# A change to a kernel

A Trainium2 kernel in Tile. Each change is traced through the code before it is run; then its result is given, and at the end why.

## The inputs

From the reference program:

~~~python
D_MODEL = 2048
BATCH = 1
SEQ = 256
DEPTH = 2
D_MIX = D_MODEL
DIFF_WIDTH = D_MIX // 2
DIFF_HEAD_DIM = 128
DIFF_V_DIM = 2 * DIFF_HEAD_DIM
DIFF_HEADS = DIFF_WIDTH // DIFF_V_DIM
MLA_V = 128
MLA_HEADS = (D_MIX - DIFF_WIDTH) // MLA_V
MLA_NOPE = 128
MLA_ROPE = 64
Q_LORA = D_MODEL // 4
KV_LORA = D_MODEL // 8
D_FF = 4 * D_MODEL
NUM_BUCKETS = 32
MAX_DISTANCE = 128
ROPE_THETA = 10000.0
Q_BLOCK = 128
EPS = 1e-6
DIFF_Q_COLS = DIFF_HEADS * 2 * DIFF_HEAD_DIM
DIFF_K_COLS = DIFF_HEADS * 2 * DIFF_HEAD_DIM
DIFF_V_COLS = DIFF_HEADS * DIFF_V_DIM
OFF_DQ = 0
OFF_DK = OFF_DQ + DIFF_Q_COLS
OFF_DV = OFF_DK + DIFF_K_COLS
OFF_CQ = OFF_DV + DIFF_V_COLS
OFF_CKV = OFF_CQ + Q_LORA
OFF_KR = OFF_CKV + KV_LORA
IN_COLS = OFF_KR + MLA_ROPE
kernel_name = "hybrid_diffattn_mla_encoder"
_drawn_inputs = setup_inputs
def setup_inputs(seed: int = 0) -> dict:
    key = jax.random.key(seed)
    ks = jax.random.split(key, 24)
    f32 = jnp.float32
    def nrm(k, shape, scale):
        return jax.random.normal(k, shape, f32) * scale
    x = jax.random.normal(ks[0], (BATCH, SEQ, D_MODEL), f32)
    c = jax.random.normal(ks[1], (BATCH, D_MODEL), f32)
    offset = jax.random.randint(ks[2], (BATCH,), 0, 1024, dtype=jnp.int32)
    positions = (offset[:, None] + jnp.arange(SEQ, dtype=jnp.int32)[None, :]).astype(jnp.int32)
    return {
        "x": x,
        "c": c,
        "positions": positions,
        "rel_bias_table": nrm(ks[3], (NUM_BUCKETS, DIFF_HEADS), 0.5),
        "w_ada": nrm(ks[4], (DEPTH, D_MODEL, 6 * D_MODEL), D_MODEL ** -0.5),
        "b_ada": nrm(ks[5], (DEPTH, 6 * D_MODEL), 0.02),
        "w_in": nrm(ks[6], (DEPTH, D_MODEL, IN_COLS), D_MODEL ** -0.5),
        "diff_lambda_q1": nrm(ks[7], (DEPTH, DIFF_HEAD_DIM), 0.1),
        "diff_lambda_k1": nrm(ks[8], (DEPTH, DIFF_HEAD_DIM), 0.1),
        "diff_lambda_q2": nrm(ks[9], (DEPTH, DIFF_HEAD_DIM), 0.1),
        "diff_lambda_k2": nrm(ks[10], (DEPTH, DIFF_HEAD_DIM), 0.1),
        "diff_subln_g": 1.0 + nrm(ks[11], (DEPTH, DIFF_V_DIM), 0.02),
        "q_norm_g": 1.0 + nrm(ks[12], (DEPTH, Q_LORA), 0.02),
        "w_uq": nrm(ks[13], (DEPTH, Q_LORA, MLA_HEADS * (MLA_NOPE + MLA_ROPE)), Q_LORA ** -0.5),
        "kv_norm_g": 1.0 + nrm(ks[14], (DEPTH, KV_LORA), 0.02),
        "w_ukv": nrm(ks[15], (DEPTH, KV_LORA, MLA_HEADS * (MLA_NOPE + MLA_V)), KV_LORA ** -0.5),
        "w_o": nrm(ks[16], (DEPTH, D_MIX, D_MODEL), D_MIX ** -0.5),
        "w_mlp_in": nrm(ks[17], (DEPTH, D_MODEL, D_FF), D_MODEL ** -0.5),
        "w_mlp_out": nrm(ks[18], (DEPTH, D_FF, D_MODEL), D_FF ** -0.5),
        "final_norm_g": 1.0 + nrm(ks[19], (D_MODEL,), 0.02),
    }
def setup_inputs(seed=0):
    import zlib
    import numpy as np
    out = dict(_drawn_inputs(seed))
    spreads = {}
    factors = {'diff_lambda_k1': 8.0,
     'diff_lambda_q2': 4.538,
     'diff_subln_g': 7.15,
     'q_norm_g': 8.0,
     'kv_norm_g': 8.0,
     'final_norm_g': 2.942}
    for name, (base, spread) in spreads.items():
        noise = np.random.default_rng([zlib.crc32(name.encode()), seed]).standard_normal(out[name].shape)
        drawn = base * np.exp(spread * noise) if base else spread * noise
        out[name] = __import__('jax').numpy.asarray(drawn.astype(out[name].dtype))
    for name, factor in factors.items():
        out[name] = (out[name] * factor).astype(out[name].dtype)
    return out
~~~

## The kernel

This version passes the check below. Parts that the changes do not touch are left out, as marked.

~~~python
import math
from contextlib import ExitStack
import numpy as np
import concourse.bass as bass
from concourse import mybir
from concourse.masks import make_identity
F32 = mybir.dt.float32
F32R = mybir.dt.float32r
I32 = mybir.dt.int32
AF = mybir.ActivationFunctionType
ALU = mybir.AluOpType
AX = mybir.AxisListType
P = 128
T = 256
D = 2048
NK = D // P
DEPTH = 2
HD = 4
HM = 8
DFF = 8192
NFB = DFF // D
EPS = 1e-6
INV_D = 1.0 / D
BUCKET_FROM = [0, 1, 2, 3, 4, 5, 6, 7, 8, 12, 16, 23, 32, 46, 64, 91, 129]
INV_FREQ = [
# ... lines 26 to 34 left out
C_DELTA = 0
C_PERM = 32
C_CB = 160
C_W2 = 168
C_FREQ = 176
C_SGN = 177
C_ONE = 178
NCONST = 180
V_BADA = 0
V_SUBLN = 192
V_QG = 196
V_KVG = 204
V_LAM = 208
V_T = 216
NVEC = 248
def two_pi_parts():
    parts, rest = [], 2.0 * math.pi
    for _ in range(6):
        e = math.floor(math.log2(rest))
        q = 2.0 ** (e - 5)
        part = math.floor(rest / q) * q
        parts.append(part)
        rest -= part
    parts.append(rest)
    return parts
# ... lines 60 to 81 left out
EARLY = {4: (0, 1), 6: (2,)}
WHOLE = 6
RATE_A0, RATE_V, RATE_A1, RATE_A2, RATE_K, RATE_K1, RATE_M = 1.1, 1.6, 0.5, 0.7, 0.6, 0.0, 0.7
FILL = "0|1|2|3||||rlm"
class Trunk:
    def __init__(self, ctx, tc, io):
        self.nc, self.tc, self.io = tc.nc, tc, io
        pool = lambda name, bufs, **k: ctx.enter_context(tc.tile_pool(name=name, bufs=bufs, **k))
        self.cp = pool("cp", 1)
        self.wp = pool("wp", 4)
# ... lines 92 to 94 left out
        self.pp = pool("pp", 8, space=bass.MemoryType.PSUM)
        self.dp = pool("dp", 1, space=bass.MemoryType.DRAM)
        self.ada_todo, self.ada_here, self.rate, self.credit = [], [], 0.0, 0.0
        self.sums, self.by_act, self.by_dve = [], [], []
# ... lines 99 to 101 left out
    def name(self, s):
        self.n += 1
        return f"{s}_{self.n}"
    def u(self, name, dt=F32):
        return self.up.tile([P, 2, T], dt, tag="u", name=self.name(name))
    def t(self, name, dt=F32):
        return self.tp.tile([P, 2, T], dt, tag="t", name=self.name(name))
    def s(self, name, n=2):
        return self.sp.tile([P, n], F32, tag=f"s{n}", name=self.name(name), bufs=8 if n < P else 1)
    def bank(self, name):
        return self.pp.tile([P, 2, T], F32, tag="b", name=self.name(name))
    def weights(self, src, width=2048, order=None):
        raw = self.raw(src, width)
        half = width // 2
        out = []
        for i in range(2):
            w, ins = self.part(raw, i, half, order and order[1], order and order[0])
            out.append(w)
        self.more_ada(ins)
        return out
    def part(self, raw, i, half, after=None, hi_after=None):
        v = raw[:, i * half : (i + 1) * half]
        hi = self.wp.tile([P, half], F32R, tag="hi", name=self.name("hi"), bufs=4)
        lo = self.wp.tile([P, half], F32R, tag="lo", name=self.name("lo"), bufs=4)
        ins = self.nc.scalar.activation(hi, v, AF.Copy)
        if hi_after is not None:
            self.behind(ins, hi_after)
        ins = self.nc.vector.tensor_tensor(lo, v, hi.bitcast(F32), ALU.subtract)
        if after is not None:
            self.behind(ins, after)
        return (hi, lo), ins
    def more_ada(self, after):
        if self.quiet:
            return
        self.ada_sums(after)
        self.credit += self.rate
        while self.credit >= 1.0 and self.ada_todo:
            self.credit -= 1.0
            self.ada_load()
    def raw(self, src, width):
        raw = self.wp.tile([P, width], F32, tag="raw", name=self.name("raw"), bufs=5)
        self.nc.sync.dma_start(raw, src)
        return raw
    def parts(self, name):
        v = self.u(name, F32R)
        return v[:, 0], v[:, 1], v.rearrange("p a b -> p (a b)")
    def split(self, val, name, wide=False):
        if not wide:
            hi, lo = self.u(name + "h", F32R), self.u(name + "l", F32R)
            self.nc.scalar.activation(hi, val, AF.Copy)
            self.nc.vector.tensor_tensor(lo, val, hi.bitcast(F32), ALU.subtract)
            return [(hi[:, i], lo[:, i]) for i in range(2)]
        out = [self.parts(name) for _ in range(2)]
        for i, (hi, lo, _) in enumerate(out):
            self.nc.scalar.activation(hi, val[:, i], AF.Copy)
            self.nc.vector.tensor_tensor(lo, val[:, i], hi.bitcast(F32), ALU.subtract)
        return out
    def mac(self, ps, w, c, m, x, first, last, shared=False, after=None):
        mm = self.nc.tensor.matmul
        hi, lo = w[0][:, c : c + m], w[1][:, c : c + m]
        ins = mm(ps, hi, x[0], start=first, stop=False, skip_group_check=shared)
        if after is not None:
            self.behind(ins, after)
        mm(ps, hi, x[1], start=False, stop=False, skip_group_check=shared)
        self.last_mac = mm(ps, lo, x[0], start=False, stop=last, skip_group_check=shared)
    def tile_cols(self, ps, src, xs, m=P):
        nk = len(xs)
        w = self.weights(src, nk * m)
        per = nk // 2
        for k in range(nk):
            self.mac(ps, w[k // per], (k % per) * m, m, xs[k], k == 0, k == nk - 1)
    def wides(self, srcs, xs):
        mm = self.nc.tensor.matmul
        nk = len(xs)
        per = nk // 2
        tiles = [(self.bank("ps"), self.weights(src, nk * P)) for src in srcs]
        part = lambda w, k, j: w[k // per][j][:, (k % per) * P : (k % per) * P + P]
        for ps, w in tiles:
            for k, x in enumerate(xs):
                mm(ps.rearrange("p a b -> p (a b)"), part(w, k, 0), x[2], start=k == 0, stop=False)
        for ps, w in tiles:
            for k, x in enumerate(xs):
                mm(ps[:, 0], part(w, k, 1), x[0], start=False, stop=k == nk - 1)
        return [ps for ps, _ in tiles]
    def pair(self, srcs, xs):
        ps = self.bank("ps")
        for j, src in enumerate(srcs):
            self.tile_cols(ps[:, j], src, xs)
        return ps
    def open_banks(self, n):
        return [self.bank("pk") for _ in range(n)]
    def by_k_weights(self, srcs, n, whole, order=None):
        out = []
        for src in srcs:
            half = src.shape[-1] // 2
            if whole:
                w = [self.wp.tile([P, half], F32, tag=tag, name=self.name("w"), bufs=4) for tag in ("hi", "lo")]
                for i in range(2):
                    self.nc.sync.dma_start(w[i], src[:, i * half : (i + 1) * half])
            else:
                w = self.weights(src, 2 * half, order)
            out.append((w, half))
        return out
    def by_k(self, banks, blocks, xs, k0, nk, n=4, whole=None, apart=False):
        for b, (w, half) in enumerate(blocks):
            for i in range(len(w) * half // (n * P)):
# ... lines 208 to 219 left out
    def wide_by_k(self, banks, blocks, xs, k0, nk):
# ... lines 221 to 224 left out
        last = None
        for g in groups:
# ... lines 227 to 240 left out
            last = ins
    def tokens_by_k(self, pss, w, xs, first, last):
        mm = self.nc.tensor.matmul
        for k, (x, (hi, lo)) in enumerate(zip(xs, w)):
            for t in range(2):
                xh, xl = (v[:, t * P : (t + 1) * P] for v in x[:2])
                ps = pss[t].rearrange("p a b -> p (a b)")
                mm(ps, xh, hi, start=first and k == 0, stop=False)
                mm(ps, xh, lo, start=False, stop=False)
                mm(ps, xl, hi, start=False, stop=last and k == len(xs) - 1)
    def rows_by_k(self, pss, w, xs, kq, ts=(0, 1)):
        mm = self.nc.tensor.matmul
        part = lambda i, h: w[i // 2][h][:, i % 2 * 512 : i % 2 * 512 + 512]
        for h in range(2):
            for i in range(4):
                for t in ts:
# ... lines 257 to 262 left out
                    else:
                        self.last_mm = mm(ps, xh[:, c], part(i, 1), start=False, stop=kq == 3 and i == 3)
    def rows(self, src, xs, c, last=False):
        pss = [self.bank("pr") for _ in range(2)]
        for kq in range(2 if last else 4):
            if last and kq == 1:
                self.first_squares()
            self.rows_by_k(pss, self.weights(src[c, kq]), xs, kq)
        if last:
            self.quiet = True
            w = [self.weights(src[c, kq]) for kq in (2, 3)]
            for t in range(2):
                for kq in (2, 3):
                    self.rows_by_k(pss, w[kq - 2], xs, kq, (t,))
        return pss
    def small(self, src, xs, n):
        w = self.weights(src)
        nk = len(xs)
        per = nk // 2
        for j in range(n):
            if j % 2 == 0:
                ps = self.bank("pss")
            for k in range(nk):
                self.mac(ps[:, j % 2], w[k // per], (k % per) * n * P + j * P, P, xs[k], k == 0, k == nk - 1)
            if j % 2:
                yield ps
    def copy(self, ps, name, scale=1.0):
        t = self.u(name)
        self.nc.scalar.activation(t, ps, AF.Copy, scale=scale)
        return t
    def ada_plan(self):
        self.mod, self.macc = {}, {}
        for l in range(DEPTH):
            for g in range(6):
                self.mod[l, g] = self.cp.tile([P, NK], F32, name=f"mod{l}{g}")
                self.macc[l, g] = self.cp.tile([P, NK], F32, name=f"macc{l}{g}")
        for l in range(DEPTH):
            for gs in ((0, 1), (2,), (3, 4), (5,)):
                self.ada_todo += [(l, g, 2 * q + i) for q in range(8) for g in gs for i in range(2)]
        self.ada_todo[1:3] = [(0, 1, 0), (0, 0, 1)]
    def ada_load(self):
        w = self.wp.tile([P, D], F32, tag="raw", name=self.name("ada"), bufs=5)
        l, g, i = self.ada_todo.pop(0)
        self.nc.sync.dma_start(w, self.io["w_ada"][l, NK * g + i])
        self.ada_here.append((w, l, g, i))
    def behind(self, ins, other):
        self.tc.add_manual_dep(
            ins.ins, other.ins.name,
            mybir.DependencyInfo(mybir.DependencyClass.NoSync, mybir.DependencyReason.DATA),
            reason="issue order",
        )
    def ada_sums(self, after=None):
# ... lines 315 to 334 left out
    def ada(self, n):
        self.ada_sums()
        for _ in range(n):
            self.ada_load()
            self.ada_sums()
    def ada_need(self, l, g, i):
        if (l, g, i) in self.ada_todo:
            self.ada(self.ada_todo.index((l, g, i)) + 1)
        if any(x[1:] == (l, g, i) for x in self.ada_here):
            self.ada_sums()
    def setup(self):
        nc, io, cp = self.nc, self.io, self.cp
        self.ada_plan()
        self.cond = cp.tile([P, D], F32, name="cond")
        ck = cp.tile([P, NK], F32, name="ck")
        nc.sync.dma_start(ck, io["ck"])
        self.vec = cp.tile([P, NVEC], F32, name="vec")
        nc.sync.dma_start(self.vec, io["vec"])
        self.eps = cp.tile([P, 1], F32, name="eps")
        nc.gpsimd.memset(self.eps, EPS)
        self.K = cp.tile([P, NCONST], F32, name="K")
        nc.sync.dma_start(self.K, io["consts"])
        self.pos = cp.tile([P, T + 8], I32, name="pos")
        nc.sync.dma_start(self.pos, io["pos"])
        self.ones = cp.tile([P, P], F32, name="ones")
        nc.gpsimd.memset(self.ones, 1.0)
        self.ident = cp.tile([P, P], F32, name="ident")
        make_identity(nc, self.ident)
        xt = [[None, None], [None, None]]
        for h in range(2):
            for t in range(2):
                xt[t][h] = self.wp.tile([P, D // 2], F32, tag=("hi", "lo")[h], name=self.name("xt"), bufs=4)
# ... lines 367 to 380 left out
        self.x = cp.tile([P, NK, T], F32, name="x")
        self.xr = self.x.rearrange("p (a b) c -> p a (b c)", a=2)
        tot = self.sp.tile([P, 2, 2], F32, tag="s22", name="xsq")
# ... lines 384 to 388 left out
        def turn(n, after=None):
            h, p = n // 4, n % 4
            ps = self.bank("px")
            for i in range(2):
                c = (2 * p + i) * P
                for t in range(2):
                    nc.tensor.transpose(ps[:, i, t * P : (t + 1) * P], xt[t][h][:, c : c + P], self.ident)
            k = 8 * h + 2 * p
            ins = nc.scalar.activation(self.x[:, k : k + 2], ps, AF.Copy)
            if after is not None:
                self.behind(ins, after)
        return tot, turn
    def fills(self):
        m = {"l": self.lambdas, "m": self.lambdas_done, "r": self.rope_setup}
        m.update({str(a): lambda a=a: self.bias_part(a) for a in range(4)})
        marks = lambda w: [self.bias_marks(int(c)) for c in w if c.isdigit()]
        return [(lambda w=w: marks(w), lambda w=w: [m[c]() for c in w]) for w in FILL.split("|")]
    def lambdas(self):
        nc = self.nc
        e = self.s("lam_e", 4)
        v = self.vec[:, V_LAM : V_LAM + 8]
        nc.vector.tensor_tensor(v[:, :4], v[:, :4], v[:, 4:], ALU.mult)
        ps = self.bank("pl")[:, 0, :4]
        nc.tensor.matmul(ps, self.ones, v[:, :4], start=True, stop=True)
        nc.scalar.activation(e, ps, AF.Copy)
        nc.scalar.activation(e, e, AF.Exp)
        self.lam_e = e
    def lambdas_done(self):
        nc, e = self.nc, self.lam_e
        self.lam = self.cp.tile([P, 2], F32, name="lam")
        self.gl = self.cp.tile([P, 2, 2], F32, name="gl")
# ... lines 420 to 428 left out
    def bias_setup(self, by_dve, by_act):
        nc, K, pos = self.nc, self.K, self.pos
        n = T + 8
        half = lambda s, dt=F32: self.up.tile([P, 2 * T], dt, tag="u", name=self.name(s))
# ... lines 433 to 447 left out
        self.bias = self.cp.tile([P, HD, 2, T], F32, name="bias")
        self.bias_kept = self.dp.tile([P, HD * 2 * T], F32, name="bias_kept")
        self.row = self.bias.rearrange("p a b c -> p (a b c)")
        self.bt = fh, fl, lh, ll
    def bias_rel(self, a, after=None):
# ... lines 453 to 455 left out
        for t in range(2):
            j = 2 * a + t
            d = self.tp.tile([P, T], F32, tag="t", name=self.name("rt"))
# ... lines 459 to 466 left out
    def bias_marks(self, a):
        nc, K = self.nc, self.K
        half = lambda s, dt=F32: self.up.tile([P, 2 * T], dt, tag="u", name=self.name(s))
# ... lines 470 to 486 left out
        ps = self.bank("pb")
# ... lines 488 to 492 left out
        def out(after):
            for h in range(HD):
                ins = nc.scalar.activation(
                    self.bias[32 * a : 32 * a + 32, h], ps[32 * h : 32 * h + 32], AF.Copy, scale=-1.0
                )
                self.behind(ins, after)
        self.bias_out = out
    def rope_setup(self):
        nc, K, pos = self.nc, self.K, self.pos
        tl = lambda s: self.tp.tile([P, T], F32, tag="t", name=self.name(s))
# ... lines 503 to 508 left out
        src = ang
        for part in two_pi_parts():
# ... lines 511 to 514 left out
        self.cos = self.cp.tile([P, T], F32, name="cos")
        self.sin = self.cp.tile([P, T], F32, name="sin")
# ... lines 517 to 523 left out
    def sumsq(self, acc, val, alone=False):
        nc = self.nc
        if alone:
            for i in range(2):
                t = self.tp.tile([P, T], F32, tag="t", name=self.name("sqa"))
# ... lines 529 to 538 left out
        return acc
    def rstd(self, acc, n, warm=False, after=None):
        nc = self.nc
        bank = self.bank("pn")
        ps, r = bank[:, 0, :2], self.s("rms")
# ... lines 544 to 559 left out
    def spread(self, out, r, tot, n):
        nc = self.nc
        nc.scalar.activation(r, tot, AF.Sqrt, bias=self.eps, scale=1.0 / n)
        ins = nc.vector.reciprocal(r, r)
        for t in range(2):
            self.last_spread = nc.tensor.matmul(
                out[:, t * P : (t + 1) * P], r[:, t : t + 1].broadcast_to([P, P]), self.ident,
                start=True, stop=True, skip_group_check=True,
            )
        return ins
    def warm(self, ps, a, n, after=None):
        for _ in range(n):
            ins = self.nc.tensor.matmul(ps, self.ident, a[:, :P], start=True, stop=True)
            if after is not None:
                self.behind(ins, after)
    def normed(self, r, k, whole):
        t = self.u("hf") if whole else self.t("hf")
        self.last_norm = self.nc.vector.tensor_tensor(
            t, self.x[:, k : k + 2], r.unsqueeze(1).broadcast_to([P, 2, T]), ALU.mult
        )
        return t
    def scaled(self, f, k, sh, sc, whole, between=None):
        nc = self.nc
        out = [self.parts("h") for _ in range(2)]
        for i, (hi, lo, _) in enumerate(out):
# ... lines 585 to 590 left out
        for i, (hi, lo, _) in enumerate(out):
# ... lines 592 to 594 left out
        def lows(after=None):
            for i, (hi, lo, _) in enumerate(out):
                low = nc.vector.tensor_tensor(lo, f[:, i], hi.bitcast(F32), ALU.subtract)
                if after is not None:
                    self.behind(low, after)
        return out, lows, ins
    def modulated(self, x, r, k, sh, sc, after=None, act=None):
        nc = self.nc
        t = self.t("ht")
        out = [self.parts("h") for _ in range(2)]
        for i, (hi, lo, _) in enumerate(out):
# ... lines 606 to 616 left out
    def latent(self, vals, g):
# ... lines 618 to 629 left out
        return out
    def norm_then_by_k(self, l, sh, sc, src):
        nc = self.nc
        end = self.last_mm
        raws = [self.raw(src[0, b], 1536) for b in range(2 - l)]
        parts = [self.part(raws[0], i, 768)[0] for i in range(2)]
# ... lines 636 to 674 left out
    def first_norm_then_by_k(self, acc, src, n, fill, early):
# ... lines 676 to 678 left out
        ps, r, s = self.bank("pn")[:, 1], self.tp.tile([P, T], F32, tag="t", name=self.name("rstd")), self.s("rms")
# ... lines 680 to 686 left out
        sh, sc = self.mod[0, 0], self.mod[0, 1]
        def ready(p):
            k = 2 * p
            t = self.normed(r, k, p < WHOLE)
            self.behind(self.last_norm, self.last_mod)
            for g in (0, 1):
                self.ada_need(0, g, k + 1)
            self.behind(self.sums[-1], self.last_norm)
            new, lows, ins = self.scaled(t, k, sh, sc, whole if p < WHOLE else None)
            h.extend(new)
            made.append(ins)
            return lows
        def first():
            nc = self.nc
            w = [[self.wp.tile([P, 6 * P], F32, tag=tag, name=self.name("w"), bufs=4) for tag in ("hi", "lo")]
                 for _ in range(2)]
            def load(i):
                self.ada_load()
                self.ada_load()
                for b in range(2):
                    nc.sync.dma_start(w[b][i], src[0, b, :, 6 * P * i : 6 * P * i + 6 * P])
            def second():
                load(1)
                self.ada_sums()
# ... lines 711 to 755 left out
    def layer(self, l, acc=None):
        nc, io = self.nc, self.io
# ... lines 758 to 761 left out
        def next_by_k(kqs):
            def f(h, whole=()):
                if not later:
                    later.extend(self.open_banks(2))
                for kq in kqs:
                    f32 = whole if 4 * kq + 4 <= len(whole) else None
                    blocks = self.by_k_weights([io["w_d"][l, kq]], 4, f32)
                    self.by_k(later, blocks, h, 4 * kq, NK, 4, f32)
            return f
# ... lines 771 to 787 left out
        kk, qn, kn, qr, vm, a, at, v, o = [], [], [], [], [], [], [], [], []
        self.mo = []
        def keys():
            ps = self.bank("pkr")
            self.tile_cols(ps[:, 0], io["w_kr"][l], h)
            self.kr = (self.rope_k_parts if l else self.rope_k)(ps[:, 0])
        def col(i, out, scale):
            def f():
                if i % 2 == 0:
                    self.ps = self.bank("ps")
                self.tile_cols(self.ps[:, i % 2], io["w_t"][l, i], h)
                if i % 2:
                    out.append(self.copy(self.ps, "k", scale))
            return f
        def up_k():
            kn.extend(self.copy(ps, "kn") for ps in self.small(io["w_uk"][l], ckv, 8))
        def up_q(b):
            qn.extend(self.copy(ps, "qn", ms) for ps in self.small(io["w_uq"][l, b], cq, 4))
        def up_r():
            if l:
                qr.extend(self.rope_q_parts(ps, ms) for ps in self.small(io["w_uq"][l, 2], cq, 4))
                return
            raw = [self.copy(ps, "qr", ms) for ps in self.small(io["w_uq"][l, 2], cq, 4)]
            qr.extend([self.rope_q(x)] * 2 for x in raw)
        def up_v():
            w = self.weights(io["w_uv"][l])
            for cg in range(2):
                pss = [self.bank("pv") for _ in range(2)]
                self.tokens_by_k(pss, [[z[:, 512 * cg : 512 * cg + 512] for z in y] for y in w], ckv, True, True)
                vm.append([self.copy(ps, "vm") for ps in pss])
        def val(cg, kq):
            def f():
                if kq == 0:
                    self.pv = [self.bank("pv") for _ in range(2)]
                w = self.weights(io["w_dv"][l, cg, kq])
                w = [[z[:, 512 * j : 512 * j + 512] for z in y] for y in w for j in range(2)]
                self.tokens_by_k(self.pv, w, h[4 * kq : 4 * kq + 4], kq == 0, kq == 3)
                if kq == 3:
                    v.append([self.copy(ps, "v").rearrange("p a b -> p (a b)") for ps in self.pv])
            return f
        def probs(hd):
            return lambda: a.append(self.diff_probs(l, hd, q[hd], kk[hd]))
        def turn(hd):
            return lambda: at.append(self.transposed(a[hd]))
# ... lines 832 to 849 left out
        for n, (i, dst, scale) in enumerate(order):
# ... lines 851 to 868 left out
        else:
            vals.pop(0)()
        turn(1)()
        mla[0]()
# ... lines 873 to 890 left out
        self.gate(l, 2)
        pss = [self.bank("pr") for _ in range(2)]
        self.rows_by_k(pss, self.weights(io["w_o"][l, 0, 0]), self.mo, 0)
        for f in (av[0][1], av[1][1], av[2][0], av[3][0]):
            f()
        self.rows_by_k(pss, self.weights(io["w_o"][l, 0, 1]), self.mo, 1)
        av[2][1]()
        av[3][1]()
        o = self.mo + o
        for kq in (2, 3):
            self.rows_by_k(pss, self.weights(io["w_o"][l, 0, kq]), o, kq)
        self.updates(pss, 0, True)
        for c in range(1, 4):
            self.updates(self.rows(io["w_o"][l], o, c, c == 3), c, True)
        self.quiet = False
        self.rate = RATE_K1 if l else RATE_K
        h, banks = self.norm_then_by_k(l, 3, 4, io["w_m0"] if l == 0 else io["w_m01"])
        self.rate = RATE_M
        late = []
        for fb in range(NFB):
            hid = []
            done = 12 - 6 * l
            for m in range(0 if fb else done, NK, 2):
                srcs = [io[f"w_m1{l}"][NK * fb + m + j - done] for j in range(2)]
                ps = self.wides(srcs, h)
                if l:
                    banks = [self.joined(banks[i : i + 2], self.t("sum")) for i in range(0, len(banks), 2)]
                for b in banks:
                    hid += self.relu2(b)
                banks = []
                hid += self.relu2(self.joined(ps, self.t("sum")))
            if fb == 1 - l:
                self.gate(l, 5)
            end = fb == NFB - 1
            for c in range(4):
                pss = self.rows(io["w_m2"][l, fb], hid, c, end and c == 3)
                if l == 0 and fb == 0:
                    late += [self.copy(ps, "y") for ps in pss]
                elif end and l:
                    self.final(pss, c)
                else:
                    if late:
                        pss = [self.added(late.pop(0), ps) for ps in pss]
                    self.updates(pss, c, end)
        self.quiet = False
    def added(self, y, ps):
        self.nc.vector.tensor_tensor(y, ps, y, ALU.add)
        return y
    def final(self, pss, c):
        nc, fg = self.nc, self.cond
        if c == 0:
            nc.sync.dma_start(fg, self.io["fg"].broadcast_to([P, D]))
            self.rr = self.s("rms")
        cols = slice(512 * c, 512 * c + 512)
        ready = []
        for t in range(2):
            self.update(pss[t].rearrange("p a b -> p (a b)"), t, c)
            self.squares(t, c)
            if c < 3:
                nc.vector.tensor_tensor(self.xs_of(t, c), self.xs_of(t, c), fg[:, cols], ALU.mult)
            else:
                ready.append(self.roots(self.rr, t)[1])
        if c < 3:
            return
        for t in range(2):
            r = self.rr[:, t : t + 1]
            parts = [self.xs_of(t, i) for i in range(4)]
            outs = [self.io["out"][t, :, 512 * i : 512 * i + 512] for i in range(4)]
            ins = nc.vector.tensor_scalar(parts[2], parts[2], r, None, ALU.mult)
            self.behind(ins, ready[1] if t else self.last_x)
            nc.sync.dma_start(outs[2], parts[2])
            other = nc.vector.scalar_tensor_tensor(parts[3], parts[3], r, fg[:, cols], ALU.mult, ALU.mult)
            self.behind(other, ins)
            if t == 0:
                self.behind(ready[1], other)
            nc.sync.dma_start(outs[3], parts[3])
            for i in range(2):
                nc.scalar.activation(parts[i], parts[i], AF.Copy, scale=r)
                (nc.scalar if t else nc.sync).dma_start(outs[i], parts[i])
    def interleave(self, heavy, light):
        n, done = len(heavy), 0
        for i, f in enumerate(heavy):
            f()
            upto = (i + 1) * len(light) // n
            for g in light[done:upto]:
                g()
            done = upto
    def gate(self, l, g):
        self.ada_need(l, g, NK - 1)
        d = self.dp.tile([NK, P], F32, name=f"gate{l}{g}")
        ps, m = self.bank("pg")[:NK, 0, :P], self.s("modT", P)
        self.nc.tensor.transpose(ps, self.mod[l, g], self.ident)
        self.nc.scalar.activation(m[:NK], ps, AF.Copy)
        self.nc.gpsimd.dma_start(d, m[:NK])
        flat = d.rearrange("k p -> (k p)").unsqueeze(0)
        self.nc.gpsimd.dma_start(self.row, flat.broadcast_to([P, D]))
    def xs_of(self, t, c):
        return self.xr[:, t, 512 * c : 512 * c + 512]
    def update(self, y, t, c):
        nc = self.nc
        tmp = self.t("yg").rearrange("p a b -> p (a b)")
        nc.vector.tensor_tensor(tmp, y, self.row[:, 512 * c : 512 * c + 512], ALU.mult)
        x = self.xs_of(t, c)
        self.last_x = nc.vector.tensor_tensor(x, x, tmp, ALU.add)
    def updates(self, pss, c, last=False):
        for t in range(2):
            self.update(pss[t].rearrange("p a b -> p (a b)"), t, c)
            if last:
                self.squares(t, c)
    def squares(self, t, c):
        if (t, c) == (0, 0):
            self.tot, self.base = self.s("xsq", 8), self.s("base", 2)
        junk = self.t("sq").rearrange("p a b -> p (a b)")
        self.last_square = self.nc.scalar.activation(
            junk, self.xs_of(t, c), AF.Square, accum_out=self.tot[:, 4 * t + c : 4 * t + c + 1]
        )
    def first_squares(self):
        nc, b = self.nc, self.base
        v = self.tot.rearrange("p (t c) -> p t c", t=2)
        nc.vector.tensor_tensor(b, v[:, :, 0], v[:, :, 1], ALU.add)
        nc.vector.tensor_tensor(b, b, v[:, :, 2], ALU.add)
        nc.vector.tensor_scalar(b, b, INV_D, EPS, ALU.mult, ALU.add)
    def roots(self, r, t):
        root = self.nc.scalar.activation(
            r[:, t : t + 1], self.tot[:, 4 * t + 3 : 4 * t + 4], AF.Sqrt, bias=self.base[:, t : t + 1], scale=INV_D
        )
        return root, self.nc.vector.reciprocal(r[:, t : t + 1], r[:, t : t + 1])
    def spread_one(self, out, r, t, after):
        self.last_spread = self.nc.tensor.matmul(
            out[:, t * P : (t + 1) * P], r[:, t : t + 1].broadcast_to([P, P]), self.ident,
            start=True, stop=True, skip_group_check=True,
        )
        self.behind(self.last_spread, after)
    def turn_in(self, p, after):
        ps = self.bank("tx")
        for i in range(2):
            k = 2 * p + i
            for t in range(2):
                ins = self.nc.tensor.transpose(
                    ps[:, i, t * P : (t + 1) * P], self.xr[:, t, k * P : (k + 1) * P], self.ident
                )
                self.behind(ins, after)
        self.last_turned = ins
        return ps
    def turn_out(self, ps, by_dve, behind):
        x = self.u("xT")
        if by_dve:
            ins = self.nc.vector.tensor_copy(x, ps)
        else:
            ins = self.nc.scalar.activation(x, ps, AF.Copy)
        if behind is not None:
            self.behind(ins, behind)
        self.last_turn = ins
        return x
    def turned(self, p, after, by_dve=False, behind=None):
        return self.turn_out(self.turn_in(p, after), by_dve, behind)
    def joined(self, ps, out, scale=1.0):
        for i in range(2):
            t = out[:, i]
            self.nc.scalar.activation(t, ps[i][:, 0], AF.Copy, scale=scale)
            self.nc.vector.scalar_tensor_tensor(t, ps[i][:, 1], scale, t, ALU.mult, ALU.add)
        return out
    def relu2(self, ps):
        r = self.t("relu")
        self.nc.scalar.activation(r, ps, AF.Relu)
        self.nc.scalar.activation(r, r, AF.Square)
        return self.split(r, "hid", True)
    def rope_k(self, ps):
        nc = self.nc
        t = self.t("krt")
        for i in range(2):
            s = slice(64 * i, 64 * i + 64)
            nc.vector.tensor_tensor(t[s, 0], ps[:64], self.cos[:64], ALU.mult)
            nc.vector.tensor_tensor(t[s, 1], ps[64:], self.sin[:64], ALU.mult)
        out = self.u("kr")
        nc.gpsimd.memset(out, 0.0)
        for i in range(2):
            s = slice(64 * i, 64 * i + 64)
            nc.vector.tensor_tensor(out[s, i], t[s, 0], t[s, 1], ALU.add)
        return out
    def rope_q(self, raw):
        nc = self.nc
        ps = self.bank("pqr")
        flat = lambda x: x.rearrange("p a b -> p (a b)")
        nc.tensor.matmul(flat(ps), self.K[:, C_PERM : C_PERM + P], flat(raw), start=True, stop=True)
        t = self.t("qrt")
        wide = lambda x: x.unsqueeze(1).broadcast_to([P, 2, T])
        nc.vector.tensor_tensor(t, ps, wide(self.sin), ALU.mult)
        nc.vector.tensor_tensor(raw, raw, wide(self.cos), ALU.mult)
        nc.vector.tensor_tensor(raw, raw, t, ALU.add)
        return raw
    def rope_k_parts(self, ps):
        nc = self.nc
        t = self.t("krt")
        for i in range(2):
            s = slice(64 * i, 64 * i + 64)
            nc.vector.tensor_tensor(t[s, 0], ps[:64], self.cos[:64], ALU.mult)
            nc.vector.tensor_tensor(t[s, 1], ps[64:], self.sin[:64], ALU.mult)
        both = self.t("krb")[:, 0]
        for i in range(2):
            s = slice(64 * i, 64 * i + 64)
            nc.vector.tensor_tensor(both[s], t[s, 0], t[s, 1], ALU.add)
        out = self.u("kr", F32R)
        nc.scalar.activation(out[:, 0], both, AF.Copy)
        nc.vector.tensor_tensor(out[:, 1], both, out[:, 0].bitcast(F32), ALU.subtract)
        return out
    def rope_q_parts(self, ps, scale):
        nc = self.nc
        raw = self.copy(ps, "qr", scale)
        rot = self.t("qrr")
        for i in range(4):
            j = i ^ 1
            nc.scalar.activation(rot[32 * i : 32 * i + 32], ps[32 * j : 32 * j + 32], AF.Copy, scale=scale)
        wide = lambda x: x.unsqueeze(1).broadcast_to([P, 2, T])
        nc.vector.tensor_tensor(rot, rot, wide(self.sin), ALU.mult)
        nc.vector.tensor_tensor(raw, raw, wide(self.cos), ALU.mult)
        nc.vector.tensor_tensor(raw, raw, rot, ALU.add)
        out = []
        for i in range(2):
# ... lines 1110 to 1115 left out
    def softmax_parts(self, s, least):
        nc = self.nc
        tot, r = self.s("tot"), self.s("r")
        for t in range(2):
            nc.scalar.activation(
                s[:, t], s[:, t], AF.Exp, bias=least[:, t : t + 1], scale=-1.0, accum_out=tot[:, t : t + 1]
            )
        nc.vector.reciprocal(r, tot)
        return r
# ... lines 1125 to 1145 left out
    def transposed(self, a):
        pt = self.bank("pt")
        for kt in range(2):
            for t in range(2):
                self.nc.tensor.transpose(pt[:, kt, t * P : (t + 1) * P], a[:, t, kt * P : (kt + 1) * P], self.ident)
        return self.copy(pt, "aT")
    def diff_steps(self, l, hd, at, v, out):
        nc = self.nc
        st = {}
# ... lines 1155 to 1172 left out
        def turn():
            o = st["o"]
            pt = self.bank("pot")
            both = [self.parts("do") for _ in range(2)]
            for d in range(2):
                for t in range(2):
                    nc.tensor.transpose(pt[:, d, t * P : (t + 1) * P], o[:, t, d * P : (d + 1) * P], self.ident)
            for d, (hi, lo, _) in enumerate(both):
                g = self.gl[:, l, d : d + 1]
                nc.scalar.activation(hi, pt[:, d], AF.Copy, scale=g)
                nc.vector.scalar_tensor_tensor(lo, pt[:, d], g, hi.bitcast(F32), ALU.mult, ALU.subtract)
            out.extend(both)
        return values, turn
    def mla_steps(self, l, hm, qn, qr, kn, vm):
        nc = self.nc
        st = {}
        def scores():
            ps = self.bank("psm")
            s, mx = self.t("sm"), self.s("mxm")
            for t in range(2):
                c = slice(t * P, (t + 1) * P)
                rope = qr[hm // 4][hm % 2][:, (hm // 2) % 2, c]
                if l:
                    steps = [(rope, self.kr[:, 0]), (rope, self.kr[:, 1])]
                else:
                    steps = [(rope, self.kr[:, hm % 2])]
                steps.insert(len(steps) * t, (qn[hm // 2][:, hm % 2, c], kn[hm // 2][:, hm % 2]))
                for i, (w, x) in enumerate(steps):
                    nc.tensor.matmul(ps[:, t], w, x, start=i == 0, stop=i == len(steps) - 1)
            for t in range(2):
                nc.vector.tensor_scalar(s[:, t], ps[:, t], -1.0, None, ALU.mult, ALU.min, accum_out=mx[:, t : t + 1])
            r = self.softmax_parts(s, mx)
            for t in range(2):
                nc.scalar.activation(s[:, t], s[:, t], AF.Copy, scale=r[:, t : t + 1])
            st["s"] = s
        def turn():
            st["t"] = self.transposed(st["s"])
        def values():
            if hm % 2 == 0:
                self.pom = self.bank("pom")
            for kt in range(2):
                c = (hm % 4) * P
                v = vm[hm // 4][kt].rearrange("p a b -> p (a b)")
                nc.tensor.matmul(self.pom[:, hm % 2], v[:, c : c + P], st["t"][:, kt], start=kt == 0, stop=kt == 1)
            if hm % 2:
                self.mo += self.split(self.pom, "mo", True)
        return scores, turn, values
    def run(self):
        nc = self.nc
        acc = self.setup()
        for l in range(DEPTH):
            self.layer(l, acc)
def _ktiles(w):
    k, n = w.shape
    return np.ascontiguousarray(w.reshape(k // P, P, n // P, P).transpose(2, 1, 0, 3)).reshape(n // P, P, k)
def _kquarters(w, c=512, per=4):
    k = w.shape[0] // P
    return np.ascontiguousarray(w.reshape(k // per, per, P, c).transpose(0, 2, 1, 3)).reshape(k // per, P, per * c)
def _kcols(w):
    return np.stack([_kquarters(np.ascontiguousarray(w[:, 512 * c : 512 * c + 512])) for c in range(w.shape[1] // 512)])
def _layout(i):
    f = {k: np.asarray(v) for k, v in i.items()}
    a = {}
    a["x"] = np.ascontiguousarray(f["x"][0].reshape(2, P, D))
    a["ck"] = np.ascontiguousarray(f["c"].reshape(NK, P).T)
    pos = f["positions"][0]
    order = [j + 4 * t for j in range(4) for t in range(2)]
    posq = np.tile(pos.reshape(8, 32).T, (4, 1))[:, order]
    a["pos"] = np.ascontiguousarray(np.concatenate([np.broadcast_to(pos, (P, T)), posq], 1))
    a["consts"] = consts()
    feat = lambda v, n: v.reshape(n, P).T
    vec = [feat(f["b_ada"][l], 96) for l in range(2)]
    vec += [feat(f["diff_subln_g"][l], 2) for l in range(2)]
    vec += [feat(f["q_norm_g"][l], 4) for l in range(2)]
    vec += [feat(f["kv_norm_g"][l], 2) for l in range(2)]
    vec += [np.stack([f[f"diff_lambda_{a}{j}"][l] for a in "qk" for l in range(2) for j in (1, 2)], 1)]
    vec += [np.repeat(f["rel_bias_table"].reshape(8, 4, HD).transpose(1, 0, 2).reshape(4, 32), 32, 0)]
    a["vec"] = np.ascontiguousarray(np.concatenate(vec, 1))
    assert a["vec"].shape == (P, NVEC)
    a["fg"] = f["final_norm_g"].reshape(1, D)
    a["w_ada"] = np.ascontiguousarray(f["w_ada"].transpose(0, 2, 1)).reshape(2, 96, P, D)
    keep = {k: [] for k in ("w_d", "w_t", "w_kr", "w_dv", "w_uq", "w_uk", "w_uv", "w_o", "w_m2")}
    for l in range(2):
        w = f["w_in"][l]
        first = np.concatenate([w[:, 3072:3840], w[:, :768]], 1)
        if l == 0:
            a["w_a"] = np.stack([_kquarters(np.ascontiguousarray(first[:, 768 * j : 768 * j + 768]), 768, 2) for j in range(2)], 1)
        else:
            a["w_a1"] = _kquarters(np.ascontiguousarray(first[:, :768]), 768, 2)[:, None]
            a["w_q1"] = _ktiles(np.ascontiguousarray(first[:, 768:]))
        keep["w_t"].append(_ktiles(np.ascontiguousarray(w[:, 1280:2048])))
        keep["w_d"].append(_kquarters(np.concatenate([w[:, 1024:1280], w[:, 768:1024]], 1)))
        keep["w_kr"].append(_ktiles(np.concatenate([w[:, 3840:3904], w[:, 3872:3904], w[:, 3840:3872]], 1))[0])
        keep["w_dv"].append(np.stack([_kquarters(w[:, 2048 + 512 * g : 2560 + 512 * g]) for g in range(2)]))
        w = f["w_uq"][l].reshape(512, HM, 192)
        nope, rope = w[:, :, :128].reshape(512, 1024), w[:, :, 128:].reshape(512, 512)
        keep["w_uq"].append(np.concatenate([_kquarters(np.ascontiguousarray(z)) for z in (nope[:, :512], nope[:, 512:], rope)]))
        w = f["w_ukv"][l].reshape(256, HM, 256)
        keep["w_uk"].append(_kquarters(np.ascontiguousarray(w[:, :, :128]).reshape(256, 1024), 1024, 2)[0])
        keep["w_uv"].append(_kquarters(np.ascontiguousarray(w[:, :, 128:]).reshape(256, 1024), 1024, 2)[0])
        w = np.concatenate([f["w_o"][l][1024:], f["w_o"][l][:1024]])
        keep["w_o"].append(_kcols(w))
        w = f["w_mlp_in"][l]
        if l == 0:
            a["w_m0"] = np.stack([_kquarters(np.ascontiguousarray(w[:, 768 * j : 768 * j + 768]), 768, 2) for j in range(2)], 1)
        else:
            a["w_m01"] = _kquarters(np.ascontiguousarray(w[:, :768]), 768, 2)[:, None]
        a[f"w_m1{l}"] = _ktiles(np.ascontiguousarray(w[:, 1536 - 768 * l :]))
        keep["w_m2"].append(np.stack([_kcols(f["w_mlp_out"][l][D * b : D * b + D]) for b in range(NFB)]))
    for k, v in keep.items():
        a[k] = np.stack(v)
    return a
def kernel(**inputs):
    import concourse.bacc as bacc
    import concourse.tile as tile
    from concourse.bass_utils import run_bass_kernel_spmd
    nc = bacc.Bacc("TRN2", target_bir_lowering=False, num_devices=1)
    arrays, io = {}, {}
    for name, a in _layout(inputs).items():
        arrays[f"in_{name}"] = a
        io[name] = nc.dram_tensor(f"in_{name}", a.shape, mybir.dt.from_np(a.dtype), kind="ExternalInput").ap()
    io["out"] = nc.dram_tensor("out_y", (2, P, D), F32, kind="ExternalOutput").ap()
    with tile.TileContext(nc) as tc, ExitStack() as ctx:
        Trunk(ctx, tc, io).run()
    r = run_bass_kernel_spmd(nc, [arrays], core_ids=[0])
    y = r.results[0]["out_y"]
    return np.ascontiguousarray(y).reshape(1, T, D)
~~~

## The check

Each version is built for the chip and then run in the instruction-level simulator with its race detector on. The run must end, and the outputs must be finite and agree with the reference within bounds. A version can fail by a data race, a semaphore race, a deadlock, NaN or inf, wrong values, a read of memory that it has not written, or a refusal by the build. The simulator fills memory that was never written with NaN and refuses most reads of bytes that still belong to an earlier tile. Tile gives a tile its slot at its first write; tiles of one tag take their slots in the order in which the code first writes them, while other ready work may be reordered; a deadlock over slots is found when the kernel is built. The race detector takes semaphore waits and drains, with what follows from them, as order. Queue order serves between TensorE's matmuls and transposes, except in the row-tile case below; on another engine it does not order a compute instruction's write after an earlier compute instruction's read, whatever the distance. It also counts as data races, when nothing orders them, two engines on one PSUM bank and 32-partition quadrant, reads included; two matmuls from different row tiles of one tiling mode into one bank and quadrant; and two Pool instructions in which different Q7 cores both read or both write the same 16 partitions, the cores being counted from each operand's start partition. A wait on an engine's compute instruction covers its earlier compute instructions. Most reads of SBUF or PSUM bytes last written under another tensor's name are refused, padding included.

## Change 1, to the kernel above

~~~diff
--- before.py
+++ after.py
@@ -908,6 +908,9 @@
         self.rate = RATE_M
         late = []
         for fb in range(NFB):
+            if l and fb:
+                self.block_by_seven(fb, h)
+                continue
             hid = []
             done = 12 - 6 * l
             for m in range(0 if fb else done, NK, 2):
@@ -921,18 +924,88 @@
                 hid += self.relu2(self.joined(ps, self.t("sum")))
             if fb == 1 - l:
                 self.gate(l, 5)
-            end = fb == NFB - 1
             for c in range(4):
-                pss = self.rows(io["w_m2"][l, fb], hid, c, end and c == 3)
+                pss = self.rows(io["w_m2"][l, fb], hid, c, fb == NFB - 1 and c == 3)
                 if l == 0 and fb == 0:
                     late += [self.copy(ps, "y") for ps in pss]
-                elif end and l:
-                    self.final(pss, c)
                 else:
                     if late:
                         pss = [self.added(late.pop(0), ps) for ps in pss]
-                    self.updates(pss, c, end)
+                    self.updates(pss, c, fb == NFB - 1)
         self.quiet = False
+    def block_by_seven(self, fb, h):
+        io = self.io
+        hid, steps, sums = [], [], []
+        for m in range(0, NK, 2):
+            both = self.t("sum")
+            for j in range(2):
+                ps = self.wides([io["w_m11"][NK * fb + m + j - 6]], h)[0]
+                self.join(ps, both[:, j])
+                if steps:
+                    steps.pop(0)()
+            r = self.relu(both)
+            parts = self.split(r, "hid", True)
+            hid += parts
+            steps = self.seven(io["w_ms"][fb - 1, m // 2], parts, r, sums, m == 0, m == NK - 2)
+        for f in steps:
+            f()
+        end = fb == NFB - 1
+        for c, pss in enumerate(self.four(sums)):
+            (self.final if end else self.updates)(pss, c)
+        for c in range(2, 4):
+            pss = self.rows(io["w_m2"][1, fb], hid, c, end and c == 3)
+            (self.final if end else self.updates)(pss, c)
+    def seven(self, src, parts, r, sums, first, last):
+        nc = self.nc
+        flat = lambda v: v.rearrange("p a b -> p (a b)")
+        raw = self.raw(src, 2048)
+        pure = [self.part(raw, 0, 512)[0], self.part(raw, 1, 1024)[0]]
+        comb = self.wp.tile([P, 2048], F32, tag="raw", name=self.name("comb"), bufs=5)
+        add = nc.vector.tensor_tensor
+        add(comb[:, :1024], raw[:, 512:1536], raw[:, :1024], ALU.subtract)
+        add(comb[:, 1024:1536], raw[:, 1024:1536], comb[:, :512], ALU.subtract)
+        add(comb[:, 1536:], comb[:, 1024:1536], raw[:, 1536:], ALU.subtract)
+        mixed = [self.part(comb, i, 1024)[0] for i in range(2)]
+        col = lambda w, i: [x[:, 512 * i : 512 * i + 512] for x in w]
+        b11, b22, b21 = col(pure[0], 0), col(pure[1], 0), col(pure[1], 1)
+        t1, t3, t2, t4 = col(mixed[0], 0), col(mixed[0], 1), col(mixed[1], 0), col(mixed[1], 1)
+        s = flat(self.t("comb"))
+        (a11, a12), (a21, a22) = [[r[:, k, P * t : P * t + P] for k in range(2)] for t in range(2)]
+        q = [s[:, P * i : P * i + P] for i in range(4)]
+        add(q[2], a11, a21, ALU.subtract)
+        add(q[0], a21, a22, ALU.add)
+        add(q[1], q[0], a11, ALU.subtract)
+        add(q[3], a12, q[1], ALU.subtract)
+        hi, lo = flat(self.u("sh", F32R)), flat(self.u("sl", F32R))
+        nc.scalar.activation(hi, s, AF.Copy)
+        add(lo, s, hi.bitcast(F32), ALU.subtract)
+        s1, s2, s3, s4 = [[v[:, P * i : P * i + P] for v in (hi, lo)] for i in range(4)]
+        (h11, h12), (_, h22) = [[[v[:, P * t : P * t + P] for v in z[:2]] for z in parts] for t in range(2)]
+        if first:
+            sums.extend(self.bank("pp") for _ in range(7))
+        def products(which):
+            def f():
+                for x, w, p in which:
+                    ps = flat(sums[p - 1])
+                    nc.tensor.matmul(ps, x[0], w[0], start=first, stop=False)
+                    nc.tensor.matmul(ps, x[0], w[1], start=False, stop=False)
+                    nc.tensor.matmul(ps, x[1], w[0], start=False, stop=last)
+            return f
+        work = [(h11, b11, 1), (h12, b21, 2), (s3, t3, 7), (s1, t1, 5), (s2, t2, 6), (s4, b22, 3), (h22, t4, 4)]
+        return [products(work[:4]), products(work[4:])]
+    def four(self, sums):
+        add = self.nc.vector.tensor_tensor
+        p1, p2, p3, p4, p5, p6, p7 = sums
+        c11, c12, c21, c22 = [self.t("y") for _ in range(4)]
+        self.nc.scalar.activation(c11, p1, AF.Copy)
+        add(c12, p6, c11, ALU.add)
+        add(c11, p2, c11, ALU.add)
+        add(c21, p7, c12, ALU.add)
+        add(c12, p5, c12, ALU.add)
+        add(c22, p5, c21, ALU.add)
+        add(c12, p3, c12, ALU.add)
+        add(c21, c21, p4, ALU.subtract)
+        return [c11, c21], [c12, c22]
     def added(self, y, ps):
         self.nc.vector.tensor_tensor(y, ps, y, ALU.add)
         return y
@@ -1046,15 +1119,18 @@
         return self.turn_out(self.turn_in(p, after), by_dve, behind)
     def joined(self, ps, out, scale=1.0):
         for i in range(2):
-            t = out[:, i]
-            self.nc.scalar.activation(t, ps[i][:, 0], AF.Copy, scale=scale)
-            self.nc.vector.scalar_tensor_tensor(t, ps[i][:, 1], scale, t, ALU.mult, ALU.add)
+            self.join(ps[i], out[:, i], scale)
         return out
+    def join(self, ps, t, scale=1.0):
+        self.nc.scalar.activation(t, ps[:, 0], AF.Copy, scale=scale)
+        self.nc.vector.scalar_tensor_tensor(t, ps[:, 1], scale, t, ALU.mult, ALU.add)
     def relu2(self, ps):
+        return self.split(self.relu(ps), "hid", True)
+    def relu(self, ps):
         r = self.t("relu")
         self.nc.scalar.activation(r, ps, AF.Relu)
         self.nc.scalar.activation(r, r, AF.Square)
-        return self.split(r, "hid", True)
+        return r
     def rope_k(self, ps):
         nc = self.nc
         t = self.t("krt")
@@ -1230,6 +1306,9 @@
     return np.ascontiguousarray(w.reshape(k // per, per, P, c).transpose(0, 2, 1, 3)).reshape(k // per, P, per * c)
 def _kcols(w):
     return np.stack([_kquarters(np.ascontiguousarray(w[:, 512 * c : 512 * c + 512])) for c in range(w.shape[1] // 512)])
+def _kblocks(w):
+    b = w.reshape(-1, 2, P, 2, 512)
+    return np.ascontiguousarray(np.concatenate([b[:, 0, :, 0], b[:, 0, :, 1], b[:, 1, :, 1], b[:, 1, :, 0]], 2))
 def _layout(i):
     f = {k: np.asarray(v) for k, v in i.items()}
     a = {}
@@ -1279,6 +1358,7 @@
             a["w_m01"] = _kquarters(np.ascontiguousarray(w[:, :768]), 768, 2)[:, None]
         a[f"w_m1{l}"] = _ktiles(np.ascontiguousarray(w[:, 1536 - 768 * l :]))
         keep["w_m2"].append(np.stack([_kcols(f["w_mlp_out"][l][D * b : D * b + D]) for b in range(NFB)]))
+    a["w_ms"] = np.stack([_kblocks(f["w_mlp_out"][1][D * b : D * b + D, :1024]) for b in range(1, NFB)])
     for k, v in keep.items():
         a[k] = np.stack(v)
     return a
~~~

### Trace

1. The hunks in order.
- Hunk 1: for `l` = 1 and `fb` = 1, 2, 3 the loop calls `block_by_seven(fb, h)`.
- Hunk 2: `end` and the `final` branch leave the old loop. It adds `block_by_seven`, `seven` and `four`. These touch PSUM tag "b" (pool `pp`, 8 slots), `wp` tags "raw" (5), "hi" and "lo" (4 each), tags "t" and "u", and the input `w_ms`.
- Hunk 3: `joined` and `relu2` are cut into `join` and `relu`, with the same instructions.
- Hunk 4: `_kblocks`, a host layout.
- Hunk 5: `a["w_ms"]`, shape [3, 8, 128, 2048].

2. Removed branch. It ran only for `l` = 1, `fb` = 3, which now goes to `block_by_seven`, where `final` is called for c = 0..3 in order. `squares` fills `tot` for c = 0..2 before `first_squares` runs inside `rows(..., last=True)` at c = 3. `gate(1, 5)` stays at `fb` = 0.

3. Layout. `_kblocks` reshapes [2048, 1024] to [8, 2, 128, 2, 512] and lays out B11, B12, B22, B21 in `raw`. `part(raw, 0, 512)` is B11 and `part(raw, 1, 1024)` is columns 1024:2048, so `b22`, `b21` match. `w_m11` has 58 tiles; the index `16*fb + m + j - 6` runs from 10 to 57.

4. Weight sums. `comb[:, :1024]` = [B12−B11, B22−B12] = T1, T3. `comb[:, 1024:1536]` = B22−T1 = T2. `comb[:, 1536:]` = T2−B21 = T4. All 2048 columns are written before `part(comb, i, 1024)` reads them, and `t1, t3, t2, t4` are unpacked in that order.

5. Activation sums. The outer index is t, so `a12` is t = 0, k = 1. `q[2]` = A11−A21 = S3, `q[0]` = S1, `q[1]` = S1−A11 = S2, `q[3]` = A12−S2 = S4. All four quarters of `s` are written. `work` pairs P1 = A11·B11, P2 = A12·B21, P3 = S4·B22, P4 = A22·T4, P5 = S1·T1, P6 = S2·T2, P7 = S3·T3, the Winograd set.

6. `four`. c12 = P6+P1 = U2; c11 = P2+P1; c21 = P7+U2 = U3; c12 = P5+U2, then plus P3; c22 = P5+U3; c21 = U3−P4, after c22 has read it. The return gives [c11, c21] for c = 0 and [c12, c22] for c = 1, indexed by t as `update` wants. Each `add` has one PSUM input, within the limit that the Trainium skill's page "PSUM — Partial Sum Buffer" sets for VectorE. The values follow the reference up to rounding and the dropped lo·lo term.

7. Accumulation flags. Each product owns a whole bank, 512 fp32 columns. `start=first` opens it at m = 0 and `stop=last` closes it at m = 14; no two groups share a bank.

8. PSUM slots: do seven long-lived banks plus `wides` fit in 8? First writes for one `fb`: ps(0,0), ps(0,1), ps(2,0), then p1, p2, p7, p5, then ps(2,1), then p6, p3, p4, then ps(4,0). From there 7 slots are held and one rotates. ps(4,0) needs ps(2,1) released, which `join` does right after its matmuls. ps(4,1) needs ps(4,0), released by its `join`, which depends on nothing later. After m = 14 `four` releases the seven and `rows` takes two. This assumes a free-pool allocation and no other live bank: `banks` is emptied at `fb` = 0, where `l` = 1 joins them. The count reaches 8 and not 9.

9. Tags "hi" and "lo", 4 slots each. `seven` makes four of each: pure0, pure1, mixed0, mixed1. Their readers are the matmuls in `products`, which are deferred: `steps.pop(0)()` runs only after the next trip's `wides` and `join`. That `wides` calls `self.weights(src, nk * P)`, which makes two more "hi" tiles, wA and wB. First-write order in the tag: pure0, pure1, mixed0, mixed1 of m = 0, then wA, wB of (m = 2, j = 0). wA needs a slot while all four are held.

10. When are those four released? pure0 (`b11`) is read only by product 1, in `work[:4]`. pure1 holds `b21` (product 2, first half) and `b22` (product 3, second half). mixed0 holds `t1`, `t3` (products 5, 7, first half). mixed1 holds `t2`, `t4` (second half). So the first half alone releases pure0 and mixed0: exactly two slots.

11. Must the first half follow `wides(2,0)`? In code it does, but ready work may be reordered unless a tag's first-write order binds it. For m = 0 it binds. The seven `sums` tiles carry tag "b", as `bank` gives every tile `tag="b"`. Their first write is `nc.tensor.matmul(ps, x[0], w[0], start=first, stop=False)` in `products`, which the code issues after `wides` has written ps(2,0). The call `self.bank("pp")` in `seven` comes earlier, but the slot is given at the first write. So p1 is first written after ps(2,0).

12. The cycle, at `l` = 1, `fb` = 1. The first write of ps(2,0) is `mm(ps..., part(w, 0, 0), x[2], start=True)`, which reads wA's "hi". wA's write needs a "hi" slot and comes after mixed1 in its tag's order, so it cannot be taken earlier. The four slots belong to pure0, pure1, mixed0, mixed1. Each is released only after products 1, 2 and 3, 5 and 7, 4 and 6. Each of those products first-writes a "b" tile that is ordered after ps(2,0). So ps(2,0) waits on wA, wA waits on a release, every release waits on a product, and every product waits on ps(2,0). The four "lo" slots are held too. No schedule escapes, since both orders are fixed by tag.

13. Could the four be fewer? `part` gives `bufs=4` to both tags, and `seven` calls it four times, twice on `raw` and twice on `comb`. The previous `wides` tiles are gone by then, which leaves zero spare slots.

14. Remaining places. Tag "raw" has `raw` and `comb` live beside the stream, both released once their parts are written; 5 slots serve. The depths of "t" and "u" are set in lines left out, so their counts and the SBUF total cannot be formed; no new tag or larger tile appears. Steps 8 and 12 do not clash: banks suffice in number, and the order is what blocks.

15. Weighing. The algebra, indices, flags and operands hold. The slot cycle of step 12 is certain on every schedule under the first-write order, and a deadlock over slots is found at build, before any value or race is seen. The forecast is a deadlock at the second trip of the first `block_by_seven`.

Verdict before the run: it deadlocks (chance of passing: 12 in 100).

### Result

The version deadlocked.

~~~text
DeadlockException: Deadlock detected!
Tile hi_2694_14642 (needed by I-14644, InstActivation from kernel.py::126) is waiting for a slot of tag 'hi' of pool 'wp' (bufs=4); all of that tag's slots are held by hi_2672_14602, hi_2674_14606, hi_2677_14614, hi_2679_14618.
Tile raw_2728_14849 (needed by I-14850, InstDMACopy from kernel.py::143) is waiting for a slot of tag 'raw' of pool 'wp' (bufs=5); all of that tag's slots are held by comb_2712_14769, raw_2693_14640, raw_2699_14697, raw_2707_14759, raw_2722_14792.
If the tiles on a line above must be live at the same time, raise bufs= for their tag or give some of them another tag.
  line 1375, in kernel: with tile.TileContext(nc) as tc, ExitStack() as ctx:
~~~

## Trying a fix

Step 12 found this: hi_2694 is wA of the second trip, and hi_2672, hi_2674, hi_2677 and hi_2679 are the four held parts; raw_2728 waits further down the stream. A repair must issue each half of the products before the `wides` that needs its slots.

~~~diff
--- before.py
+++ after.py
@@ -940,8 +940,8 @@
             both = self.t("sum")
             for j in range(2):
+                if steps:
+                    steps.pop(0)()
                 ps = self.wides([io["w_m11"][NK * fb + m + j - 6]], h)[0]
                 self.join(ps, both[:, j])
-                if steps:
-                    steps.pop(0)()
             r = self.relu(both)
             parts = self.split(r, "hid", True)
~~~

Now p1, p2, p7 and p5 are first written before ps(2,0), so the first half frees pure0 and mixed0 for wA and wB; the second half likewise precedes ps(2,1). Banks still reach eight: seven sums and one rotating bank. The open risk is tag "t", whose depth is left out: `four` holds four tiles while `update` needs another. Printed uses make a depth above four likely but do not prove it. Chance of passing: 82 in 100.

The patched version passed the check.

The run confirms that first-write order was the obstacle: moving two lines cures the deadlock. It also shows that "t", whose depth the forecast guessed at, holds at least five tiles. The patched version was not run on a chip. "A repair must issue each half" is false: the first half alone frees two slots, and more slots could also serve if SBUF has room, which left-out lines decide. Given up, on every trip: a `wides` issued between the making of the parts and the first half of their products, though the cycle of step 12 needs products that first-write the seven banks, and only those issued at m = 2 do.

## Why change 1 failed

Two rules of the check decide the case: tiles of one tag are first written in code order, and a deadlock over slots is found at build. In the old kernel's `wides` and `rows` up to four 'hi' tiles are made before their readers, but those readers are issued directly after, before a fifth tile is first written. The cycle lies in how the changed kernel orders its demand for slots; the patch changes that order and no `bufs`.

On a chip. The build stops while the instructions are being ordered, so no program exists and nothing reaches a chip.

The trace in hindsight. The forecast was right. Steps 9 to 12 decided it. Step 14's "5 slots serve" is not refuted: the message shows all five 'raw' slots held and a sixth tile waiting, but likely as a consequence of the 'hi' stall, and the patched version passes with the same five slots. Steps 8 and 14 rested on left-out lines. The patched version keeps seven banks beside one rotating bank, the same sums and `four`, which settles in the simulator the doubts on bank count, the depths of "t" and "u", and the values. The trace named no second fault.

To carry over. When a change defers the readers of pooled tiles past later code, count the tiles of each tag that stay live across that code against `bufs`. Then check whether anything holds the deferred readers behind the instruction that needs the next slot, for example data that they take from it, or, as here, a tile that they first-write in a tag whose order puts them later.
